# A change to a kernel

A Trainium2 kernel in raw Bass. Each change is traced through the code before it is run; then its result is given, and at the end why.

## The inputs

From the reference program:

~~~python
D_MODEL = 1024
BATCH = 1
SEQ = 512
DEPTH = 2
GRID_W = 64
CTX_LEN = 256
MIX_W = D_MODEL
DA_HEAD_DIM = 64
DA_W = MIX_W // 2
DA_HEADS = DA_W // (2 * DA_HEAD_DIM)
FN_W = MIX_W - DA_W
FN_GROUPS = 4
FN_GW = FN_W // FN_GROUPS
Q_BLOCK = 128
ROPE_THETA = 10000.0
ROPE_AXIS_DIM = DA_HEAD_DIM // 2
HY_FILTER_EMB = 33
HY_FILTER_HIDDEN = 64
HY_DECAY_TARGET = 1e-2
HY_FAST_DECAY = 0.3
HY_SLOW_DECAY = 1.5
FFN_HIDDEN = ((8 * D_MODEL // 3 + 127) // 128) * 128
N_MOD = 6
LN_EPS = 1e-5
F32 = jnp.float32
N_MIXERS = 2
N_HEADS = 8
HEAD_DIM = D_MODEL // N_HEADS
CHUNK = 64
N_GROUPS = 4
EXPERTS_PER_GROUP = 8
N_EXPERTS = N_GROUPS * EXPERTS_PER_GROUP
TOP_K = 2
D_EXPERT = D_MODEL // 2
MOE_BLOCK = 128
EPS = 1e-6
_drawn_inputs = setup_inputs
def setup_inputs(seed=0):
    out = dict(first_inputs(seed))
    for name, value in second_inputs(seed + 1).items():
        if name != "x":
            out[name + "_2"] = value
    return out
def setup_inputs(seed=0):
    import zlib
    import numpy as np
    out = dict(_drawn_inputs(seed))
    spreads = {}
    factors = {'ffn_conv_b': 3.782,
     'da_lam_q2': 2.94,
     'da_subln_g': 8.0,
     'hy_conv_b': 3.182,
     'hy_f_b1': 3.11,
     'hy_f_freq': 4.501,
     'ctx_2': 3.297,
     'c_ctx_2': 4.459,
     'onorm_a_2': 3.862}
    for name, (base, spread) in spreads.items():
        noise = np.random.default_rng([zlib.crc32(name.encode()), seed]).standard_normal(out[name].shape)
        drawn = base * np.exp(spread * noise) if base else spread * noise
        out[name] = jnp.asarray(drawn.astype(out[name].dtype))
    for name, factor in factors.items():
        out[name] = (out[name] * factor).astype(out[name].dtype)
    return out
~~~

## The kernel

This version passes the check below. Parts that the changes do not touch are left out, as marked.

~~~python
import math
from contextlib import ExitStack
import numpy as np
import concourse.bass as bass
from concourse import mybir
F32 = mybir.dt.float32
F32R = mybir.dt.float32r
I32 = mybir.dt.int32
U32 = mybir.dt.uint32
ALU = mybir.AluOpType
ACT = mybir.ActivationFunctionType
AX = mybir.AxisListType
ds = bass.ds
P = 128
D = 1024
KD = D // P
T = 512
TC = 256
# ... lines 19 to 25 left out
NT = T // P
NTC = TC // P
NTA = NT + NTC
KEYS = TC + T
# ... lines 30 to 33 left out
GRID_W = 64
# ... lines 35 to 56 left out
def _const_layout():
    at = 0
    for name, n in (("ident", P), ("ones", P), ("one_over_d", P), ("one_over_p", P), ("swap", P),
# ... lines 60 to 65 left out
def _constants():
# ... lines 67 to 71 left out
    put("ident", j == i)
    put("ones", 1.0)
    put("one_over_d", 1.0 / D)
# ... lines 75 to 108 left out
    out = {"const": c, "masks": masks, "rope": rope, "fm_cs": cs, "fm_l": fl, "hy_fwd": fwd,
           "hy_back": back, "hy_z": z, "hy_decay": decay}
    return {k: np.ascontiguousarray(v, dtype=np.float32) for k, v in out.items()}
class Core:
# ... lines 113 to 115 left out
        parts = (("fixed", 0, RING0), ("ring", RING0, W0), ("work", W0, ARENA))
# ... lines 117 to 119 left out
        self.ps = stack.enter_context(nc.psum_tensor("psum", [P, 8, 512], F32))
# ... lines 121 to 130 left out
    def shared(self, name, n):
        if name not in self.kept:
            self.kept[name] = [self.sem(name), 0]
        s, base = self.kept[name]
        self.kept[name][1] += n
        return s, base
# ... lines 137 to 142 left out
    def view(self, at, *dims):
        n = int(np.prod(dims))
        v = self.columns(at, n)
        if len(dims) == 1:
            return v
        names = "abcde"[:len(dims)]
        return v.rearrange(f"p ({' '.join(names)}) -> p {' '.join(names)}", **dict(zip(names[:-1], dims[:-1])))
# ... lines 150 to 153 left out
    def pair(self, bank, n):
        return self.ps.rearrange("p b n -> p (b n)")[:, 512 * bank:512 * bank + n]
    def const(self, name):
        a, n = _CONST_COLS[name]
        return self.columns(CONST0 + a, n)
# ... lines 159 to 179 left out
    def load_slab(self, sp, n):
        if n >= SLOTS:
            sp.wait_ge(self.slab_out[n % SLOTS], n // SLOTS)
        for (off, dims), src in self.slabs[n][0]:
            sp.dma_start(self.view(RING0 + (n % SLOTS) * SLOT + off, *dims), src)\
# ... lines 185 to 201 left out
class Stage:
    def __init__(self, core):
        self.c = core
    def tensor(self, pe): pass
    def scalar(self, act): pass
    def vector(self, dve): pass
    def gpsimd(self, pool): pass
    def sync(self, sp): pass
class Load(Stage):
# ... lines 211 to 213 left out
    def scalar(self, act):
        c, d = self.c, self.c.d
        act.dma_start(c.view(CONST0, NCONST), d["const"]).then_inc(self.loaded, 16)
# ... lines 217 to 233 left out
class Modulation(Stage):
    def __init__(self, core, layer, w, bias, cond, cond_ctx, acc=None, slabs=(0, 12)):
# ... lines 236 to 238 left out
        self.first, self.slabs = slabs[0], slabs[1] - slabs[0]
# ... lines 240 to 271 left out
    def tensor_slab(self, pe, s):
        c = self.c
        q = self.before(s)
        for i, (_, col) in enumerate(self.jobs[s]):
            pe.wait_ge(self.summed, self.base + q + i + 1)
            for j in range(4):
                ins = pe.matmul(c.ps[:, 7, col + j:col + j + 1], c.view(self.acc + 512 * ((q + i) % 4) + 128 * j, P),
                                c.const("ones")[:, 0:1], start=True, stop=True)
# ... lines 280 to 308 left out
        dve.tensor_tensor(v, v, self.c.pars(gain), ALU.mult)
class Norm(Stage):
    def __init__(self, core, src, dst, tokens, centre, scale, shift, scratch=None, after=None):
        super().__init__(core)
        self.scratch = W0 if scratch is None else scratch
# ... lines 314 to 329 stand in the diff
        self.next, self.first = stage, first
    def wait_tile(self, eng, k):
        if self.after:
            eng.wait_ge(self.tiles, self.after.tiles0 + k + 1)
    def early(self, pe, k):
        if self.centre:
            self.mean_tile(pe, k)
        else:
            self.var_tile(pe, k)
    def mean_tile(self, pe, k):
        self.wait_tile(pe, k)
        ins = pe.matmul(self.c.ps[:, 0, 0:self.t], self.c.const("one_over_d"), self.src[:, k, :],
                        start=(k == 0), stop=(k == KD - 1))
# ... lines 343 to 354 stand in the diff
        c = self.c
        began = self.after is not None and self.after.leads
        if self.centre and not began:
            for k in range(KD):
                self.mean_tile(pe, k)
# ... lines 360 to 387 stand in the diff
        return k if self.first else KD + k
    def square(self, act, k):
        if not self.centre:
            self.wait_tile(act, k)
        src = self.dst if self.centre else self.src
        act.activation(self.c.view(self.scratch + 512 * k, self.t), src[:, k, :], ACT.Square).then_inc(self.act, 1)
    def scalar(self, act):
        c, t = self.c, self.t
        if self.next and self.first:
            self.next.open_units(act)
        for k in range(KD):
            if self.centre:
                act.wait_ge(self.dve, self.dve0 + k + 1)
# ... lines 401 to 408 stand in the diff
            v = self.dst[:, k, :]
            if self.shift is None:
                ins = act.activation(v, v, ACT.Copy, scale=self.scale(k))
            else:
                ins = act.activation(v, v, ACT.Identity, scale=self.scale(k), bias=self.shift(k))
            ins.then_inc(self.tiles, 1)
            if self.next:
                act.wait_ge(self.tiles, self.tiles0 + k + 1)
                self.next.parts.lift(act, self.part(k))
    leads = False
UNITS = 3
# ... lines 420 to 423 left out
def three(c, pe, out, w_high, w_low, x_high, x_low, start, stop):
    for i, (w, x) in enumerate(((w_high, x_high), (w_high, x_low), (w_low, x_high))):
        ins = pe.matmul(out, c.rounded(w), c.rounded(x), start=(start and i == 0), stop=(stop and i == 2))
    return ins
class Parts:
    def __init__(self, core, src, src_high, count, units):
        self.c = core
        self.src = [(v[:, k, :], h[:, k, :]) for v, h in zip(src, src_high) for k in range(KD)]
        self.units = units
        self.raised, self.raised0 = core.shared("parts_raised", len(self.src))
        self.cut, self.cut0 = core.shared("parts_cut", len(self.src) + 1)
        self.made, self.made0 = core.shared("parts_high", count)
        self.low, self.low0 = core.shared("parts_low", count - 1)
    def unit_high(self, u):
        return self.units[u % len(self.units)]
    def open_high(self, act, first, second):
        high(self.c, act, self.unit_high(0), first).then_inc(self.made, 1)
        high(self.c, act, self.unit_high(1), second).then_inc(self.made, 1)
    def lift(self, act, q):
        v, v_high = self.src[q]
        high(self.c, act, v_high, v).then_inc(self.raised, 1)
    def open_low(self, dve, first):
        dve.wait_ge(self.made, self.made0 + 1)
        low(self.c, dve, first, self.unit_high(0)).then_inc(self.cut, 1)
    def lower(self, dve, q):
        v, v_high = self.src[q]
        dve.wait_ge(self.raised, self.raised0 + q + 1)
        low(self.c, dve, v, v_high).then_inc(self.cut, 1)
    def make_high(self, act, u, w, full, done):
        if full:
            act.wait_ge(full, done)
        high(self.c, act, self.unit_high(u), w).then_inc(self.made, 1)
    def make_low(self, pool, u, w):
        pool.wait_ge(self.made, self.made0 + u + 1)
        low(self.c, pool, w, self.unit_high(u)).then_inc(self.low, 1)
    def ready(self, pe, u):
        if u == 0:
            pe.wait_ge(self.cut, self.cut0 + 1)
        else:
# ... lines 463 to 468 stand in the diff
            if u == 0:
                self.ready_source(pe, k)
            x, x_high = self.src[k]
            ins = three(self.c, pe, out, self.unit_high(u)[:, k, :], w[:, k, :], x_high, x, k == 0, k == KD - 1)
        return ins
def unit_ring(core, at, n):
    return [core.view(at + KD * P * u, KD, P) for u in range(n)]
class Project(Stage):
    def __init__(self, core, w, src, gate, keep, room):
# ... lines 478 to 482 left out
        self.full, self.base = core.shared("tile_full", KD)
        self.parts = Parts(core, [src], [core.view(room, KD, T)], KD, unit_ring(core, room + KD * T, UNITS))
    def unit(self, m):
        return self.c.slot(self.n[m // 4], KD, 512)[:, :, P * (m % 4):P * (m % 4) + P]
    def tensor(self, pe):
        c = self.c
        for m in range(KD):
            self.parts.product(pe, c.ps[:, m, :], m, self.unit(m)).then_inc(self.full, 1)
# ... lines 491 to 496 left out
    def scalar(self, act):
        c = self.c
        c.arrived(act, self.n[0])
        self.parts.open_high(act, self.unit(0), self.unit(1))
        for k in range(KD):
            self.parts.lift(act, k)
        self.parts.make_high(act, 2, self.unit(2), None, 0)
        for m in range(UNITS, KD):
            if m == 4:
                c.arrived(act, self.n[1])
            self.parts.make_high(act, m, self.unit(m), self.full, self.base + m - UNITS + 1)
            if not self.norm.centre and m > UNITS:
                self.norm.square(act, m - UNITS - 1)
    def vector(self, dve):
        c = self.c
        self.parts.open_low(dve, self.unit(0))
        for k in range(KD):
            self.parts.lower(dve, k)
        for m in range(1, UNITS):
            self.parts.make_low(dve, m, self.unit(m))
# ... lines 517 to 519 left out
        for m in range(KD):
            if m + UNITS < KD:
                self.parts.make_low(dve, m + UNITS, self.unit(m + UNITS))
            dve.wait_ge(self.full, self.base + m + 1)
            dve.scalar_tensor_tensor(out=c.x[:, m, :], in0=c.ps[:, m, :], scalar=self.gate(m),
                                     in1=c.x[:, m, :], op0=ALU.mult, op1=ALU.add).then_inc(self.tiles, 1)
A_Q = W0
A_K = A_Q + HEADS * T
# ... lines 528 to 536 left out
A_MIX = H0
A_HIGH = A_P + 4 * T
A_UNIT = A_HIGH + KD * T
class AttentionIn(Stage):
    BESIDE = [2, 5, 8, 12, 14, 17, 19, 20]
    def __init__(self, core, side):
# ... lines 543 to 554 left out
        self.full, self.base = core.shared("tile_full", len(self.tiles))
        self.free, self.freed = core.shared("tile_used", len(self.tiles))
        self.h_high, self.hc_high = core.view(A_HIGH, KD, T), core.view(A_V + 512 * NTC, KD, TC)
        self.v_high = core.view(A_UNIT, KD, 512)
        self.parts = Parts(core, [core.h, core.hc], [self.h_high, self.hc_high], 16, unit_ring(core, A_UNIT, 4))
    def unit(self, u):
        w = self.c.slot(self.n["qkfv"[u // 4]], KD, 512)
        if u >= 12:
            return w[:, 2 * (u - 12):2 * (u - 12) + 2, :].rearrange("p k n -> p (k n)")
# ... lines 564 to 569 stand in the diff
    def tensor(self, pe):
        c = self.c
        def swap(r):
            pe.wait_ge(self.rope_in, r + 1)
            pe.matmul(c.ps[:, 4 + r % 2, :], c.const("swap"), c.view(A_RAW + 512 * (r % 2), T),
                      start=True, stop=True).then_inc(self.swapped, 1)
        for i, (kind, m) in enumerate(self.tiles):
# ... lines 577 to 580 left out
            if kind == "v":
                hi, lo, cols = ((self.hc_high, c.hc, slice(P * m, P * m + P)) if m < NTC else
                                (self.h_high, c.h, slice(P * (m - NTC), P * (m - NTC) + P)))
                for k in range(KD):
                    if m == 0 and k % 2 == 0:
                        self.parts.ready(pe, 12 + k // 2)
                    ins = three(c, pe, ps, hi[:, k, cols], lo[:, k, cols], self.v_high[:, k, :], w[:, k, :],
                                k == 0, k == KD - 1)
            else:
                u = {"q": 0, "k": 4, "kc": 4, "f": 8}[kind] + m
                x_high, x, n = (self.hc_high, c.hc, TC) if kind == "kc" else (self.h_high, c.h, T)
                self.parts.ready(pe, u)
                for k in range(KD):
                    if i == 0:
                        self.parts.ready_source(pe, k)
                    if (kind, m) == ("kc", 0):
                        self.parts.ready_source(pe, KD + k)
                    ins = three(c, pe, ps[:, 0:n], self.unit_high(u)[:, k, :], self.unit(u)[:, k, :],
                                x_high[:, k, :], x[:, k, :], k == 0, k == KD - 1)
            ins.then_inc(self.full, 1)
# ... lines 601 to 608 left out
    def gpsimd(self, pool):
        for u in range(1, 16):
            w, w_high = self.unit(u), self.unit_high(u)
            pool.wait_ge(self.parts.made, self.parts.made0 + u + 1)
            low(self.c, pool, w, w_high).then_inc(self.parts.low, 1)
    def scalar(self, act):
# ... lines 615 to 619 left out
        for u in range(2, 16):
            if u in (4, 8, 12):
                c.arrived(act, self.n["qkfv"[u // 4]])
            if u >= 4:
                act.wait_ge(self.full, self.base + (u - 4 if u < 8 else u) + 1)
            high(c, act, self.unit_high(u), self.unit(u)).then_inc(self.parts.made, 1)
    def vector(self, dve):
# ... lines 627 to 629 left out
        def rotate(r):
            m = r % 4
            dst = c.view(A_Q + T * m, T) if r < 4 else c.view(A_K + KEYS * m + TC, T)
# ... lines 633 to 635 left out
            dve.tensor_tensor(dst, c.view(A_RAW + 512 * (r % 2), T), cos, ALU.mult)
            dve.drain()
            dve.tensor_tensor(dst, dst, tmp, ALU.add)
        for i, (kind, m) in enumerate(self.tiles):
            dve.wait_ge(self.full, self.base + i + 1)
# ... lines 641 to 646 left out
            elif kind == "kc":
                dve.tensor_copy(c.view(A_K + KEYS * m, TC), ps[:, 0:TC]).then_inc(self.free, 1)
            elif kind == "v":
# ... lines 650 to 657 left out
class Attention(Stage):
# ... lines 659 to 700 left out
    def tensor(self, pe):
        c = self.c
        pe.wait_ge(self.lam_prod, 1)
        pe.matmul(c.ps[:, 7, 0:2], c.const("ones")[0:64, :], self.lamp[0:64, :], start=True, stop=True)\
# ... lines 705 to 707 left out
        for h in range(HEADS):
            for t in range(NT):
# ... lines 710 to 715 left out
                for kt in range(NTA):
                    ins = pe.transpose(c.ps[:, 4 + kt // 4, P * (kt % 4):P * (kt % 4) + P],
                                       self.e(i, 0)[:, P * kt:P * kt + P], c.const("ident"))
# ... lines 719 to 727 left out
            pe.matmul(c.ps[:, 7, :], c.const("one_over_p"), c.view(A_TMP, T), start=True, stop=True)\
                .then_inc(self.ms, 1)
    def scalar(self, act):
# ... lines 731 to 734 left out
        for h in range(HEADS):
# ... lines 736 to 747 left out
            act.activation(c.view(A_TMP + T, T), c.ps[:, 7, :], ACT.Sqrt, bias=c.eps(0)).then_inc(self.std, 1)
    def vector(self, dve):
# ... lines 750 to 760 left out
        for h in range(HEADS):
            for t in range(NT):
                i = NT * h + t
                dve.wait_ge(self.exp, i + 1)
                dve.reciprocal(self.sm, self.sm)
# ... lines 766 to 778 left out
            dve.reciprocal(rstd, rstd)
            dve.drain()
            dst = c.view(A_MIX + T * h, T)
            dve.tensor_tensor(dst, c.ps[:, 6, :], rstd, ALU.mult)
            dve.drain()
            dve.tensor_scalar(dst, dst, self.gain, None, ALU.mult).then_inc(self.out_used, 1)
class FourierMix(Stage):
    def __init__(self, core):
        super().__init__(core)
        self.table, self.full, self.free, self.done = (core.sem("fm_" + n) for n in ("table", "full", "free", "done"))
# ... lines 789 to 794 left out
    def tensor(self, pe):
        c = self.c
        pe.wait_ge(self.table, 32)
        for i in range(16):
# ... lines 799 to 801 left out
            pe.matmul(c.ps[:, i % 4, 0:256], c.view(A_F + T * g + P * t, P), self.cs, start=True, stop=True)\
                .then_inc(self.full, 1)
# ... lines 804 to 810 left out
    def vector(self, dve):
        c = self.c
        for i in range(16):
            g, t = i // NT, i % NT
            dve.wait_ge(self.full, i + 1)
# ... lines 816 to 819 left out
F_ACT = W0
# ... lines 821 to 829 left out
class FfnIn(Stage):
    def __init__(self, core, i, side):
# ... lines 832 to 845 left out
        self.full, self.full0 = core.shared("tile_full", 2 * NF)
        self.centre, self.centre0 = core.shared("tile_centre", 2 * NF)
        self.conv, self.conv0 = core.shared("tile_used", 2 * NF)
        self.gelu, self.gelu0 = core.shared("gelu", NF)
        self.parts = Parts(core, [core.h], [core.view(F_PARTS, KD, T)], 2 * NF, unit_ring(core, F_PARTS + KD * T, UNITS))
# ... lines 851 to 856 stand in the diff
    def tensor(self, pe):
        c = self.c
        for j, (s, q) in enumerate(self.tiles):
# ... lines 860 to 866 stand in the diff
            if q == 3:
                c.used(pe.drain(), n)
    def scalar(self, act):
        c, i = self.c, self.i
        def make_high(j, done):
            if j < 2 * NF:
                if j % 4 == 0:
                    c.arrived(act, self.n[j // 4])
                self.parts.make_high(act, j, self.unit(j), self.full if done else None, done)
        make_high(2, 0)
        for j, (s, q) in enumerate(self.tiles):
            m = 2 * s + q % 2 + NF * (q // 2)
            act.wait_ge(self.full, self.full0 + j + 1)
            make_high(j + UNITS, self.full0 + j + 1)
# ... lines 881 to 885 left out
            act.activation(buf, c.ps[:, j % 7, :], ACT.Identity, scale=c.par(f"ffn_conv_w{i}1", m),
                           bias=c.par(f"ffn_conv_b{i}", m)).then_inc(self.centre, 1)
            if q >= 2:
                a = 4 * s + q - 2
                act.wait_ge(self.conv, self.conv0 + a + 1)
                act.activation(c.view(F_ACT + T * (2 * s + q - 2), T), c.view(F_BUF + T * (q - 2), T), ACT.Gelu)\
# ... lines 892 to 898 stand in the diff
            m = 2 * s + q % 2 + NF * (q // 2)
            dve.wait_ge(self.centre, self.centre0 + j + 1)
            buf = c.view(F_BUF + T * q, T)
            ins = conv3(dve, buf, c.ps[:, j % 7, :], c.par(f"ffn_conv_w{i}0", m), c.par(f"ffn_conv_w{i}2", m), T)
            if q >= 2:
# ... lines 904 to 906 left out
                dst = c.view(F_ACT + T * g, T)
                ins = dve.tensor_tensor(dst, dst, buf, ALU.mult)
            ins.then_inc(self.conv, 1)
            if j + UNITS < 2 * NF:
                self.parts.make_low(dve, j + UNITS, self.unit(j + UNITS))
# ... lines 912 to 915 left out
class FfnOut(Stage):
    def __init__(self, core, i, gate):
# ... lines 918 to 922 left out
        self.full, self.base = core.shared("tile_full", KD)
# ... lines 924 to 930 left out
    def row_high(self, kt):
        return self.c.view(F_BUF + D * (kt % UNITS), D)
    def src(self, kt):
        return self.c.view(F_ACT + T * kt, T)
    def src_high(self, kt):
        return self.c.view(F_BUF + D * UNITS + T * (kt % UNITS), T)
    def tensor(self, pe):
        c = self.c
        for kt in range(NF):
            pe.wait_ge(self.cut, self.cut0 + kt + 1)
            pe.wait_ge(self.low, self.low0 + kt + 1)
            for m in range(KD):
                cols = slice(P * m, P * m + P)
                ins = three(c, pe, c.ps[:, m, :], self.row_high(kt)[:, cols], self.row(kt)[:, cols],
                            self.src_high(kt), self.src(kt), kt == 0, kt == NF - 1)
                if kt == NF - 1:
                    ins.then_inc(self.full, 1)
# ... lines 948 to 951 left out
    def scalar(self, act):
        c = self.c
        for kt in range(NF):
            if kt % 4 == 0:
                c.arrived(act, self.n[kt // 4])
            if kt >= UNITS:
                act.wait_ge(self.free, self.free0 + kt - UNITS + 1)
            high(c, act, self.row_high(kt), self.row(kt)).then_inc(self.made, 1)
            high(c, act, self.src_high(kt), self.src(kt)).then_inc(self.raised, 1)
    def vector(self, dve):
        c = self.c
        for kt in range(NF):
# ... lines 964 to 966 left out
            low(c, dve, self.src(kt), self.src_high(kt)).then_inc(self.cut, 1)
        dve.tensor_scalar(c.x, c.x, ALPHA, None, ALU.mult)
        dve.drain()
        for m in range(KD):
            dve.wait_ge(self.full, self.base + m + 1)
# ... lines 972 to 984 left out
class HyenaFilter(Stage):
# ... lines 986 to 1005 left out
        core.hy_norm = core.view(ADA0 + 256 - 16, KD)
# ... lines 1007 to 1029 left out
    def vector(self, dve):
# ... lines 1031 to 1048 left out
        for t in range(NT):
            for q in range(4):
                i = 4 * t + q
                dst = (self.hf if q < 2 else self.hb)[:, t, 512 * (q % 2):512 * (q % 2) + 512]
                dve.wait_ge(self.raw, i + 1)
                ins = dve.tensor_tensor(dst, c.ps[:, i % 4, :], self.decay[:, t, 512 * (q % 2):512 * (q % 2) + 512],
                                        ALU.mult)
                if t == 0 and q >= 2:
                    dve.drain()
                    ins = dve.memset(dst[0:1, :], 0.0)
# ... lines 1059 to 1070 left out
        dve.reciprocal(c.hy_norm, c.ps[:, 7, 0:KD])
# ... lines 1072 to 1075 left out
    def tensor(self, pe):
# ... lines 1077 to 1091 left out
        for m in range(KD):
            for t in range(NT):
                ins = pe.matmul(c.ps[:, 7, m:m + 1], self.absum[:, t, P * m:P * m + P], c.const("ones")[:, 0:1],
# ... lines 1095 to 1097 left out
        for j in range(16):
# ... lines 1099 to 1101 left out
            src = self.hf if part == 0 else self.hb
            for t in range(NT):
                ins = pe.matmul(c.ps[:, j % 4, :], self.tab[:, part, t, P * f:P * f + P],
                                src[:, t, 512 * half:512 * half + 512], start=(t == 0), stop=(t == NT - 1))
            ins.then_inc(self.spec, 1)
        pe.wait_ge(self.spec_out, 16)
class HyenaIn(Stage):
    def __init__(self, core, side):
# ... lines 1110 to 1120 left out
        self.full, self.full0 = core.shared("tile_full", 24)
        self.centre, self.centre0 = core.shared("tile_centre", 24)
        self.conv, self.conv0 = core.shared("tile_used", 24)
        self.parts = Parts(core, [core.h], [core.view(Y_TAB, KD, T)], 24, unit_ring(core, HC0, 2))
    def unit(self, j):
        return self.c.slot(self.n[j // 4], KD, 512)[:, :, P * (j % 4):P * (j % 4) + P]
    def dst(self, j):
        c = self.c
        if j < 8:
            return c.view(Y_HB + T * j, T)
# ... lines 1131 to 1136 stand in the diff
    def tensor(self, pe):
        c = self.c
        for j, m in enumerate(self.order):
# ... lines 1140 to 1146 stand in the diff
                self.side.tensor_slab(pe, j // 2 - 2)
        for s in (10, 11):
            self.side.tensor_slab(pe, s)
    def scalar(self, act):
        c = self.c
        for j, m in enumerate(self.order):
            act.wait_ge(self.full, self.full0 + j + 1)
            if j + 2 < 24:
                if (j + 2) % 4 == 0:
                    c.arrived(act, self.n[(j + 2) // 4])
                self.parts.make_high(act, j + 2, self.unit(j + 2), None, 0)
            if 10 <= j < 16:
                act.wait_ge(self.conv, self.conv0 + j - 1)
            act.activation(self.dst(j), c.ps[:, j % 7, :], ACT.Identity, scale=c.par("hy_conv_w1", m),
                           bias=c.par("hy_conv_b", m)).then_inc(self.centre, 1)
    def gpsimd(self, pool):
        for j in range(1, 24):
            self.parts.make_low(pool, j, self.unit(j))
    def vector(self, dve):
        c = self.c
        self.side.vector_slab(dve, 0)
        for j, m in enumerate(self.order):
            dve.wait_ge(self.centre, self.centre0 + j + 1)
            ins = conv3(dve, self.dst(j), c.ps[:, j % 7, :], c.par("hy_conv_w0", m), c.par("hy_conv_w2", m), T)
            if 8 <= j < 16:
                dve.drain()
                x1 = self.dst(j - 8)
                ins = dve.tensor_tensor(x1, x1, self.dst(j), ALU.mult)
# ... lines 1175 to 1178 left out
class HyenaConv(Stage):
# ... lines 1180 to 1187 left out
        core.mix = self.x0
# ... lines 1189 to 1192 left out
    def tensor(self, pe):
        c = self.c
        for i in range(8):
# ... lines 1196 to 1198 left out
            for m in range(4):
                ins = pe.transpose(c.ps[:, i % 4, P * m:P * m + P], self.v[:, 4 * half + m, P * t:P * t + P],
                                   c.const("ident"))
# ... lines 1202 to 1256 left out
class ShortConv(Stage):
    def __init__(self, core):
        super().__init__(core)
        w = core.d["w_in_b_2"][0]
        self.order = [m for part in (1, 2, 0) for m in range(8 * part, 8 * part + 8)]
        self.n = [core.slab(k_slab(w, P * self.order[4 * s], P * self.order[4 * s] + 512)) for s in range(6)]
        self.full, self.full0 = core.shared("tile_full", 24)
        self.free, self.free0 = core.shared("tile_used", 24)
# ... lines 1265 to 1270 stand in the diff
    def tensor(self, pe):
        c = self.c
# ... lines 1273 to 1279 stand in the diff
        c = self.c
        self.parts.make_high(act, 2, self.unit(2), None, 0)
        for j in range(UNITS, 24):
            if j % 4 == 0:
                c.arrived(act, self.n[j // 4])
            self.parts.make_high(act, j, self.unit(j), self.full, self.full0 + j - UNITS + 1)
# ... lines 1286 to 1292 stand in the diff
            ps = c.ps[:, j % 8, :]
            u, y = c.view(B_U + T * m, T), c.view(B_Y + T * m, T)
            if j + UNITS < 24:
                self.parts.make_low(dve, j + UNITS, self.unit(j + UNITS))
            dve.wait_ge(self.full, self.full0 + j + 1)
# ... lines 1298 to 1307 left out
            for tap, name in ((-1, "conv_b0"), (1, "conv_b2")):
                dve.drain()
                if m < 4:
                    uv = u.rearrange("p (r g) -> p r g", r=rows)
                    yv = y.rearrange("p (r g) -> p r g", r=rows)
                    src = uv[:, :, 0:GRID_W - 1] if tap < 0 else uv[:, :, 1:GRID_W]
                    dst = yv[:, :, 1:GRID_W] if tap < 0 else yv[:, :, 0:GRID_W - 1]
                else:
                    src = u[:, 0:T - GRID_W] if tap < 0 else u[:, GRID_W:T]
                    dst = y[:, GRID_W:T] if tap < 0 else y[:, 0:T - GRID_W]
                dve.scalar_tensor_tensor(out=dst, in0=src, scalar=c.par(name, m), in1=dst,
# ... lines 1319 to 1342 left out
class DeltaGates(Stage):
    def __init__(self, core):
        super().__init__(core)
        self.n = core.slab(k_slab(core.d["w_in_a_2"][0], 4 * D, 4 * D + 32))
        (self.rows, self.full, self.sigmoid, self.shifted, self.soft, self.gate, self.summed) = (
            core.sem("gate_" + n) for n in ("rows", "full", "sigmoid", "shifted", "soft", "gate", "summed"))
# ... lines 1349 to 1352 left out
    def tensor(self, pe):
# ... lines 1354 to 1356 left out
        for t in range(NTA):
            for k in range(KD):
                src = c.hc[:, k, P * t:P * t + P] if t < NTC else c.h[:, k, P * (t - NTC):P * (t - NTC) + P]
                ins = pe.matmul(c.ps[:, 0, 32 * t:32 * t + 32], src, w[:, k, :], start=(k == 0), stop=(k == KD - 1))
        ins.then_inc(self.full, 1)
        c.used(pe.drain(), self.n)
        pe.wait_ge(self.gate, 1)
        pe.matmul(c.ps[:, 1, 0:96], c.const("cum_f"), c.view(G_G, 96), start=True, stop=True)
        pe.matmul(c.ps[:, 2, 0:96], c.const("cum_b"), c.view(G_G, 96), start=True, stop=True).then_inc(self.summed, 1)
    def scalar(self, act):
# ... lines 1367 to 1372 left out
        act.wait_ge(self.full, 1)
# ... lines 1374 to 1381 left out
    def vector(self, dve):
        c = self.c
        def row(v):
            return v.unsqueeze(1).to_broadcast([P, NTA, 16])
# ... lines 1386 to 1399 left out
class DeltaHeads(Stage):
    PER = {"slab": 64, "full": 6, "centre": 5, "conv": 5, "silu": 5, "square": 3, "sumsq": 4,
           "std": 2, "root": 2, "unit": 2, "turned": 2, "turned_out": 2, "cols": 2, "rows": 2, "grown": 2, "tt": 2, "eg": 1,
# ... lines 1403 to 1405 left out
    def __init__(self, core):
# ... lines 1407 to 1419 left out
        self.root = v(G_MIX + KD * T + T, 14)
        core.mix = v(G_MIX, KD, T)
        self.before = len(core.slabs)
        slots = [RING0 + SLOT * ((self.before + i) % SLOTS) for i in range(SLOTS)]
        self.slab_high = v(slots[1], 4, KD, P)
        self.src = {False: (v(slots[2], KD, T), core.h, T), True: (v(slots[3], KD, TC), core.hc, TC)}
# ... lines 1426 to 1443 left out
    def pool_head(self, pool, h):
# ... lines 1445 to 1450 left out
        def grown(l):
            last = P - 1 if l == 0 else 0
# ... lines 1453 to 1455 left out
            pool.tensor_copy(self.gl[:, l, :], g.rearrange("p (t n) -> p t n", n=P)[:, :, last])
        def mask(l):
            m = self.c.view(G_MASK + P * (7 * l + 1), P).unsqueeze(1).to_broadcast([P, NTA, P])
# ... lines 1459 to 1474 left out
        for l in range(2):
            beta = self.beta[:, l, :].unsqueeze(2).to_broadcast([P, NTA, P])
# ... lines 1477 to 1486 left out
    def wait_mixed(self, eng, h, name, n):
        first = {"cols": 1, "square": 2, "sumsq": 2, "std": 1, "root": 1}[name]
# ... lines 1489 to 1495 left out
    def sync(self, sp):
# ... lines 1497 to 1506 left out
        with sp.Fori(0, DHEADS - 1) as h:
            self.wait(sp, h, "full", 6)
            load(h + 1)
        self.wait(sp, DHEADS - 1, "full", 6)
# ... lines 1511 to 1519 left out
    def vector(self, dve):
        for q, (x_high, x, _) in enumerate(self.src.values()):
            for k in range(KD):
                dve.wait_ge(self.raised, self.raised0 + KD * q + k + 1)
                low(self.c, dve, x[:, k, :], x_high[:, k, :]).then_inc(self.cut, 1)
# ... lines 1525 to 1528 left out
        self.unit(dve, 0, 0)
# ... lines 1530 to 1532 left out
    def scalar(self, act):
        for part in range(4):
            self.weight_high(act, 0, part)
        for x_high, x, _ in self.src.values():
            for k in range(KD):
                high(self.c, act, x_high[:, k, :], x[:, k, :]).then_inc(self.raised, 1)
# ... lines 1539 to 1546 left out
    def project(self, pe, h, i, ks):
        c = self.c
        part, ctx = self.TILES[i]
        x_high, x, n = self.src[ctx]
        first = isinstance(h, int)
# ... lines 1552 to 1555 left out
        for k in ks:
            if first and i < 2:
                pe.wait_ge(self.cut, self.cut0 + (KD if ctx else 0) + k + 1)
            ins = three(c, pe, c.ps[:, 4 + i % 4, 0:n], self.slab_high[:, part, k, :], self.slab_dst()[:, part, k, :],
                        x_high[:, k, :], x[:, k, :], k == 0, k == KD - 1)
        if ks[-1] == KD - 1:
            ins.then_inc(self.s["full"], 1)
    def lengths(self, pe, h, squares, roots):
        c, ident = self.c, self.c.const("ident")
# ... lines 1565 to 1571 left out
        pe.wait_ge(self.s["root"], roots + 1)
# ... lines 1573 to 1583 left out
    def turn_keys(self, pe, h):
        self.wait(pe, h, "unit", 2)
# ... lines 1586 to 1594 left out
    def evacuate(self, act, h, i):
# ... lines 1596 to 1599 left out
        self.wait(act, h, "full", i + 1)
        if i < 5:
            act.activation(self.dest(i), c.ps[:, 4 + i % 4, 0:TC if ctx else T], ACT.Copy, scale=self.col(1, part))\
                .then_inc(s["centre"], 1)
# ... lines 1604 to 1608 left out
    def convolve(self, dve, h, i):
        part, ctx = self.TILES[i]
        self.wait(dve, h, "centre", i + 1)
# ... lines 1612 to 1622 left out
    def roots(self, act, sums, bank, cols):
        act.wait_ge(self.s["sumsq"], sums + 1)
        n = cols.stop - cols.start
        act.activation(self.root[:, cols], self.c.ps[:, bank, 0:n], ACT.Sqrt, bias=self.c.eps(1)).then_inc(self.s["std"], 1)
    def invert(self, dve, std, cols):
        dve.wait_ge(self.s["std"], std + 1)
        dve.reciprocal(self.root[:, cols], self.root[:, cols])
        dve.drain().then_inc(self.s["root"], 1)
    def unit(self, dve, sums, std):
        c = self.c
        self.invert(dve, std, slice(0, NTA + NT))
        dve.wait_ge(self.s["sumsq"], sums + 2)
        for v, rows, scale in ((self.k, c.pair(6, KEYS), 1.0), (self.q, c.ps[:, 4, :], P ** -0.5)):
            dve.scalar_tensor_tensor(out=v, in0=v, scalar=scale, in1=rows, op0=ALU.mult, op1=ALU.mult)\
                .then_inc(self.s["unit"], 1)
    def tensor_head(self, pe, h, more):
        c, s = self.c, self.s
        ident = c.const("ident")
# ... lines 1641 to 1652 left out
        self.wait(pe, h, "unit", 2)
# ... lines 1654 to 1682 left out
        def update(v, l):
            TT, A = self.lane(l, L_TT, NTA, P), self.lane(l, L_A, NTA, P)
            self.wait(pe, h, "a_out", 2 * l + 1 if v == 1 else 4 * v - 3 + l)
            for t in range(NTA):
# ... lines 1687 to 1689 left out
                ins = pe.matmul(c.pair(4 * l + 2, KEYS)[:, cols], A[:, t, :], TT[:, t, :], start=False, stop=True,
                                skip_group_check=True)
# ... lines 1692 to 1747 left out
        self.wait_mixed(pe, h, "root", 2 if more else 1)
        for t in range(NT):
            ins = pe.matmul(c.ps[:, 2, P * t:P * t + P], self.root[:, NTA + NT + t:NTA + NT + t + 1].to_broadcast([P, P]),
                            ident, start=True, stop=True)
# ... lines 1752 to 1816 left out
    def vector_head(self, dve, h, more):
        c, s = self.c, self.s
        for dst, src in ((self.g, G_G), (self.beta, G_BETA), (self.gcum, G_GC)):
# ... lines 1820 to 1830 left out
        ident = c.const("ident").unsqueeze(1).to_broadcast([P, NTA, P])
# ... lines 1832 to 1834 left out
        def decayed(l):
            last = P - 1 if l == 0 else 0
# ... lines 1837 to 1964 left out
        self.both = new(NT, EXPERTS)
# ... lines 1966 to 2130 left out
class Experts(Stage):
# ... lines 2132 to 2160 left out
        first = eng.value_load(self.plan_first[0:1, BLOCKS:BLOCKS + 1], min_val=3, max_val=BLOCKS // 2 - 1)
# ... lines 2162 to 2164 left out
    def unit_high(self, o, u):
        at = (6 * (o + self.i) + u) % self.DEEP
        return self.c.view(M_HI + SLOT // 2 * at, SLOT // 2)
# ... lines 2168 to 2174 left out
    def sync(self, sp):
        sp.wait_ge(self.c.stage_end, 4 * self.number)
        first, more = self.steps(sp)
        def load(step, i, o, j, fresh=False, after=None):
# ... lines 2179 to 2184 left out
            src = (self.w1, self.w3, self.w2)[j][ds(e, 1)].rearrange("a (k p) n -> p (a k) n", p=P)
            sp.dma_start(self.slot(s, *((KD, 512) if j < 2 else (4, D))), src).then_inc(self.w_in[s], 16)
# ... lines 2187 to 2236 left out
        first, more = self.steps(pool)
# ... lines 2238 to 2262 left out
    def tensor(self, pe):
        c = self.c
        ident = c.const("ident")
        first, more = self.steps(pe)
# ... lines 2267 to 2331 left out
    def scalar(self, act):
        c = self.c
        first, more = self.steps(act)
        def make_high(i, o, u):
# ... lines 2336 to 2340 left out
            act.activation(c.rounded(self.unit_high(o, u)), self.unit_raw(o, u), ACT.Copy).then_inc(self.made, 1)
# ... lines 2342 to 2393 left out
    def vector(self, dve):
        c = self.c
        first, more = self.steps(dve)
        def make_low(i, o, u):
            dve.wait_ge(self.made, self.units(i, o, u))
            low(c, dve, self.unit_raw(o, u), self.unit_high(o, u)).then_inc(self.low, 1)
        def product(i, o):
            dve.wait_ge(self.silu, 2 * i + (o + 2))
            self.wait_units(dve, i, o, 3)
            dve.wait_ge(self.hturned, 2 * i + (o + 1))
            dve.tensor_tensor(self.hh, self.s_sb, c.ps[:, 3, :], ALU.mult).then_inc(self.prod, 1)
# ... lines 2405 to 2512 left out
        before = add(Norm(c, c.x, c.h, T, True, g(i, 1), g(i, 0), scratch=Y_HF if i else W0), joined=True)
# ... lines 2514 to 2568 left out
        core = Core(nc, d, stack)
# ... lines 2570 to 2661 left out
~~~

## The check

Each version is built for the chip and then run in the instruction-level simulator with its race detector on. The run must end, and the outputs must be finite and agree with the reference within bounds. A version can fail by a data race, a semaphore race, a deadlock, NaN or inf, wrong values, a read of memory that it has not written, or a refusal by the build. The simulator fills memory that was never written with NaN and refuses most reads of bytes that still belong to an earlier tile.

## Change 1, to the kernel above

~~~diff
--- before.py
+++ after.py
@@ -314,16 +314,16 @@
         self.src, self.dst, self.t, self.centre = src, dst, tokens, centre
         self.scale, self.shift = scale, shift
         self.after, self.next = after, None
-        self.pe, self.pe0 = core.shared("norm_pe", 3 if centre else 2)
+        self.pe, self.pe0 = core.shared("norm_pe", 2 if centre else 1)
         self.dve, self.dve0 = core.shared("norm_dve", (KD if centre else 0) + 1 + KD)
         self.act, self.act0 = core.shared("norm_act", KD + 1)
         if centre:
             self.mean_done, self.dve_inv = self.pe0 + 1, self.dve0 + KD + 1
         else:
             self.mean_done, self.dve_inv = None, self.dve0 + 1
-        self.rows_done = self.pe0 + (3 if centre else 2)
+        self.var_done = self.pe0 + (2 if centre else 1)
         self.tiles, self.tiles0 = core.shared("x_tile", KD)
-        self.root = core.view(self.scratch + 512 * KD, NT)
+        self.root = core.view(self.scratch + 512 * KD, tokens)
         self.bank = 1 if centre else 0
         self.behind = 1 if centre else UNITS + 1
     def follow(self, stage, first):
@@ -343,12 +343,9 @@
         if k == KD - 1:
             ins.then_inc(self.pe, 1)
     def var_tile(self, pe, k):
-        n = self.t // P
         pe.wait_ge(self.act, self.act0 + k + 1)
-        for b in range(n):
-            ins = pe.matmul(self.c.ps[:, self.bank, b:b + 1], self.c.view(self.scratch + 512 * k + P * b, P),
-                            self.c.const("one_over_d")[:, 0:1], start=(k + b == 0), stop=(k == KD - 1),
-                            skip_group_check=True)
+        ins = pe.matmul(self.c.ps[:, self.bank, 0:self.t], self.c.const("one_over_d"),
+                        self.c.view(self.scratch + 512 * k, self.t), start=(k == 0), stop=(k == KD - 1))
         if k == KD - 1:
             ins.then_inc(self.pe, 1)
     def tensor(self, pe):
@@ -360,28 +357,24 @@
         if self.centre or not began:
             for k in range(KD):
                 self.var_tile(pe, k)
-        pe.wait_ge(self.dve, self.dve_inv)
-        for b in range(self.t // P):
-            ins = pe.matmul(c.ps[:, 2, P * b:P * b + P], self.root[:, b:b + 1].to_broadcast([P, P]), c.const("ident"),
-                            start=True, stop=True)
-        ins.then_inc(self.pe, 1)
+        pe.wait_ge(self.act, self.act0 + KD + 1)
     def vector(self, dve):
         c, t = self.c, self.t
-        if self.next and self.first:
-            self.next.parts.open_low(dve, self.next.unit(0))
         if self.centre:
             dve.wait_ge(self.pe, self.mean_done)
             for k in range(KD):
                 dve.tensor_tensor(self.dst[:, k, :], self.src[:, k, :], c.ps[:, 0, 0:t], ALU.subtract)\
                     .then_inc(self.dve, 1)
+        if self.next and self.first:
+            self.next.parts.open_low(dve, self.next.unit(0))
+            self.next.second_low(dve)
         dve.wait_ge(self.act, self.act0 + KD + 1)
-        dve.reciprocal(self.root[:, 0:t // P], self.root[:, 0:t // P])
+        dve.reciprocal(self.root, self.root)
         dve.drain().then_inc(self.dve, 1)
         src = self.dst if self.centre else self.src
-        dve.wait_ge(self.pe, self.rows_done)
         for k in range(KD + 2):
             if k < KD:
-                dve.tensor_tensor(self.dst[:, k, :], src[:, k, :], c.ps[:, 2, 0:t], ALU.mult).then_inc(self.dve, 1)
+                dve.tensor_tensor(self.dst[:, k, :], src[:, k, :], self.root, ALU.mult).then_inc(self.dve, 1)
             if self.next and k >= 2:
                 self.next.parts.lower(dve, self.part(k - 2))
     def part(self, k):
@@ -401,8 +394,8 @@
                 self.square(act, k)
             elif self.after is None or not self.after.leads or k >= KD - UNITS - 1:
                 self.square(act, k)
-        act.wait_ge(self.pe, self.rows_done - 1)
-        act.activation(self.root[:, 0:t // P], c.ps[:, self.bank, 0:t // P], ACT.Sqrt,
+        act.wait_ge(self.pe, self.var_done)
+        act.activation(self.root, c.ps[:, self.bank, 0:t], ACT.Sqrt,
                        bias=c.eps(0 if self.centre else 1)).then_inc(self.act, 1)
         for k in range(KD):
             act.wait_ge(self.dve, self.dve_inv + k + 1)
@@ -463,6 +456,16 @@
             pe.wait_ge(self.low, self.low0 + u)
     def ready_source(self, pe, q):
         pe.wait_ge(self.cut, self.cut0 + q + 2)
+    def first_two(self, pe, outs, ws):
+        self.ready(pe, 0)
+        self.ready(pe, 1)
+        last = []
+        for k in range(KD):
+            self.ready_source(pe, k)
+            x, x_high = self.src[k]
+            last = [three(self.c, pe, outs[u], self.unit_high(u)[:, k, :], ws[u][:, k, :], x_high, x,
+                          k == 0, k == KD - 1) for u in range(2)]
+        return last
     def product(self, pe, out, u, w):
         self.ready(pe, u)
         for k in range(KD):
@@ -564,6 +567,8 @@
         return w[:, :, P * (u % 4):P * (u % 4) + P]
     def unit_high(self, u):
         return self.parts.unit_high(u).rearrange("p k n -> p (k n)") if u >= 12 else self.parts.unit_high(u)
+    def second_low(self, dve):
+        pass
     def open_units(self, act):
         self.c.arrived(act, self.n["q"])
         self.parts.open_high(act, self.unit(0), self.unit(1))
@@ -851,6 +856,8 @@
     def unit(self, j):
         s, q = self.tiles[j]
         return self.c.slot(self.n[s], 2, KD, 256)[:, q // 2, :, P * (q % 2):P * (q % 2) + P]
+    def second_low(self, dve):
+        self.parts.make_low(dve, 1, self.unit(1))
     def open_units(self, act):
         self.c.arrived(act, self.n[0])
         self.parts.open_high(act, self.unit(0), self.unit(1))
@@ -860,7 +867,12 @@
             n = self.n[s]
             if j >= 7:
                 pe.wait_ge(self.conv, self.conv0 + j - 6)
-            self.parts.product(pe, c.ps[:, j % 7, :], j, self.unit(j)).then_inc(self.full, 1)
+            if j == 0:
+                zero, one = self.parts.first_two(pe, (c.ps[:, 0, :], c.ps[:, 1, :]), (self.unit(0), self.unit(1)))
+                zero.then_inc(self.full, 1)
+                one.then_inc(self.full, 1)
+            elif j > 1:
+                self.parts.product(pe, c.ps[:, j % 7, :], j, self.unit(j)).then_inc(self.full, 1)
             if q == 2 and s:
                 for q_side in ([0] if s == 1 else []) + self.beside[s - 1]:
                     self.side.tensor_slab(pe, q_side)
@@ -892,7 +904,7 @@
                     .then_inc(self.gelu, 1)
     def vector(self, dve):
         c, i = self.c, self.i
-        for j in range(1, UNITS):
+        for j in range(2, UNITS):
             self.parts.make_low(dve, j, self.unit(j))
         self.side.vector_slab(dve, 0)
         for j, (s, q) in enumerate(self.tiles):
@@ -1131,6 +1143,8 @@
         if j < 16:
             return c.view(Y_BUF + T * (j % 2), T)
         return c.view(Y_HF + T * (j - 16), T)
+    def second_low(self, dve):
+        pass
     def open_units(self, act):
         self.c.arrived(act, self.n[0])
         self.parts.open_high(act, self.unit(0), self.unit(1))
@@ -1140,7 +1154,12 @@
             n = self.n[j // 4]
             if j >= 7:
                 pe.wait_ge(self.conv, self.conv0 + j - 6)
-            self.parts.product(pe, c.ps[:, j % 7, :], j, self.unit(j)).then_inc(self.full, 1)
+            if j == 0:
+                zero, one = self.parts.first_two(pe, (c.ps[:, 0, :], c.ps[:, 1, :]), (self.unit(0), self.unit(1)))
+                zero.then_inc(self.full, 1)
+                one.then_inc(self.full, 1)
+            elif j > 1:
+                self.parts.product(pe, c.ps[:, j % 7, :], j, self.unit(j)).then_inc(self.full, 1)
             if j % 4 == 3:
                 c.used(pe.drain(), n)
             if j % 2 == 0 and j >= 4:
@@ -1265,6 +1284,8 @@
         self.parts = Parts(core, [core.h], [core.view(B_END, KD, T)], 24, unit_ring(core, B_END + KD * T, UNITS))
     def unit(self, j):
         return self.c.slot(self.n[j // 4], KD, 512)[:, :, P * (j % 4):P * (j % 4) + P]
+    def second_low(self, dve):
+        self.parts.make_low(dve, 1, self.unit(1))
     def open_units(self, act):
         self.c.arrived(act, self.n[0])
         self.parts.open_high(act, self.unit(0), self.unit(1))
@@ -1273,7 +1294,12 @@
         for j, m in enumerate(self.order):
             if j >= 8:
                 pe.wait_ge(self.free, self.free0 + j - 7)
-            self.parts.product(pe, c.ps[:, j % 8, :], j, self.unit(j)).then_inc(self.full, 1)
+            if j == 0:
+                zero, one = self.parts.first_two(pe, (c.ps[:, 0, :], c.ps[:, 1, :]), (self.unit(0), self.unit(1)))
+                zero.then_inc(self.full, 1)
+                one.then_inc(self.full, 1)
+            elif j > 1:
+                self.parts.product(pe, c.ps[:, j % 8, :], j, self.unit(j)).then_inc(self.full, 1)
             if j % 4 == 3:
                 c.used(pe.drain(), self.n[j // 4])
     def scalar(self, act):
@@ -1286,7 +1312,7 @@
     def vector(self, dve):
         c = self.c
         rows = T // GRID_W
-        for j in range(1, UNITS):
+        for j in range(2, UNITS):
             self.parts.make_low(dve, j, self.unit(j))
         for j in range(24):
             m = j % 8
~~~

### Trace

1. The diff in order.
- Norm counts: `norm_pe` reserves 2 or 1 instead of 3 or 2, `rows_done` becomes `var_done`, and `root` grows from 4 to `tokens` columns.
- `var_tile`: one matmul of `one_over_d` by the squares into bank 1 (centre) or bank 0.
- Norm PE tail: the spread into bank 2 goes, and a wait on `norm_act` comes in.
- Norm DVE: `open_low` moves behind the subtractions, `second_low` is added, and the products read `root`.
- Norm ACT: Sqrt covers all tokens.
- Parts: new `first_two`.
- AttentionIn and HyenaIn get an empty `second_low`. FfnIn and ShortConv get a real one, and their DVE loops start at 2.
- FfnIn, HyenaIn and ShortConv join tiles 0 and 1 through `first_two`.

2. Does the new variance have the same value? The old form put the squares as lhsT, one column of 1/D as rhs, giving one token per partition, and later spread it by identity. The new form has lhsT `one_over_d` [128,128] and rhs squares [128,t]. The result is [128,t], and every partition holds the sum over features divided by D. With `start=(k == 0)` and `stop=(k == KD - 1)`, it is 512 fp32, exactly one 2 KiB bank; TC gives 256 columns. Per the Trainium skill's PSUM page, the first matmul clears the bits and overwrites, and the rest accumulate. `skip_group_check` is no longer needed because only one group is open in the bank. The value holds.

3. Semaphore counts of Norm.
- Centre: `norm_pe` gets mean (+1) and variance (+1), which makes 2, and `var_done = pe0 + 2`. `mean_done = pe0 + 1` still fits.
- Not centre: one increment, `var_done = pe0 + 1`.
- `norm_dve`, centre: 8 subtractions, 1 drain, 8 products = 17 = KD + 1 + KD. `dve_inv = dve0 + 9` is the drain, and ACT waits for `dve_inv + k + 1`, which is product k.
- `norm_act`: 8 squares and 1 Sqrt = KD + 1. PE and DVE both wait for this value.
No count is left over for the next user of the shared names.

4. Can PE overwrite a bank still being read? After Norm, PE may write banks 0 and 1 at once. Bank 1 was read by Sqrt, and `pe.wait_ge(self.act, self.act0 + KD + 1)` follows that. Bank 0 in the centre case was read by the 8 subtractions. ACT's square k waits `dve0 + k + 1`, so the Sqrt increment comes after all of them. Without centring, Sqrt itself is the bank 0 reader. Bank 2 is no longer used by the Norm. Inside Project, `early` writes bank 0 only after tile k's wait (`wait_tile`, or through the square), so DVE has finished with bank 0 from tile 0. The wider output stays in that same bank.

5. Is `root` ordered? Sqrt writes it, DVE waits for KD + 1, inverts in place, and drains before the products. The drain matters, since the skill's VectorE page warns of stale same-engine reads. A second Norm's Sqrt could rewrite `root` while the first Norm's products read it. ACT's last loop waits for `dve_inv + 8` before it leaves, so all readers have finished. Similarly, ACT has waited for `var_done` before the next Norm's squares, so PE has read the scratch.

6. Where do the extra columns lie? With scratch W0 the range is W0+4096 to W0+4608, formerly to W0+4100.
- AttentionIn: A_Q takes 2048 columns and A_K 4·768 = 3072, so A_K spans 2048 to 5120. DVE writes A_K only after the Norm.
- FfnIn: F_ACT starts at W0. The gelu writes follow tile results, and NF = 22 rows of 512 reach 11264. PE cannot issue tile 0 until the lowered sources exist, and those follow the products.
- ShortConv: B_U and B_Y are written after `full`.
- Hyena: scratch is Y_HF, so the range is Y_HF+4096 to Y_HF+4608. The filter's hf holds NT·1024 = 4096 columns there. What follows it is in unprinted lines. If it were Y_HB, `dst(j)` writes it only after tile 0, hence after all products. If it were Y_TAB, `lift` on ACT would write it while DVE still reads `root` for later k. The printed lines do not decide this, nor where G_MASK lies during the Delta Norms.

7. Does moving `open_low` block anything? ACT's `open_units` comes first in its Norm and increments `made` twice without needing DVE. DVE subtracts on `mean_done`, then waits `made0 + 1`, then `made0 + 2` in `second_low`. PE's mean and variance need neither `cut` nor `low`. `cut` still counts 1, then the sources from 2 on. No cycle follows.

8. Who lowers unit 1 exactly once? FfnIn and ShortConv do so in `second_low`, and their later loop makes unit 2 (`range(2, 3)`). HyenaIn's pool runs `range(1, 24)` and AttentionIn's pool `range(1, 16)`, and their `second_low` is empty. `low` reaches `low0 + 1` for unit 1 in all cases. The slab is present because `open_high` follows `c.arrived`.

9. `first_two` by hand. `ready(0)` waits `cut0 + 1` and `ready(1)` waits `low0 + 1`. Trip k = 0 waits `cut0 + 2` and writes three products in bank 0 and three in bank 1, starting each. Trip 3 waits `cut0 + 5` and accumulates. Trip 7 waits `cut0 + 9`, which is 1 + 8 increments, and stops both. Could two open groups clear each other's bits? They sit in different banks, and `first_mm` clears only its own bank. The list from trip 7 returns the last matmul of each, so `full` gets +1 and +1 in tile order. The skill's TensorE page says matmuls complete in program order. Tile j = 1 issues no third increment because of `elif j > 1`.

10. Reuse of the high units. HyenaIn has two: ACT at j = 0 waits `full0 + 1`, then `make_high(2)` overwrites unit_high(0). The increment is on bank 0's final matmul, the last reader of unit 0; the three after it read unit 1. At j = 1 it waits `full0 + 2` before overwriting unit_high(1), and PE had waited for pool's low of unit 1. FfnIn and ShortConv use `j - UNITS + 1`: unit 3 waits for `full0 + 1`, which also holds. The bank ring is 0, 1, then 2 to 6 (or 7), with the old waits from 7 (or 8). In FfnIn, slab 0 is released at q == 3, after tile 1. HyenaIn and ShortConv release at j = 3.

11. Operand legality. The product has two SBUF inputs, both starting at partition 0, and Sqrt reads one PSUM bank. The DVE mean subtraction still has a single PSUM input.

12. Weighing. Counts, banks, accumulation and the joined tiles all close. The riskiest new access is DVE's read of the widened `root`, closed by the Sqrt increment, the drain and ACT's product waits; its placement after Y_HF stays undecided by the printed layout. The forecast is that the version passes, with a data race as the main residual.

Verdict before the run: it passes the check (chance of passing: 77 in 100).

### Result

The version passed the check. It also gave the right result on a Trainium2 chip.

## Why change 1 passed

A near version failed with a data race:

~~~text
PsumBankConflict: PSUM bank conflict (core 0): PE WRITE(psum) and the earlier Activation READ(psum) both use PSUM bank 1, partitions 0-31, and nothing orders them: the earlier instruction is Activation instruction #41 and engine PE is only synchronized with Activation instructions through #40.
Prior Instruction I-11264 : ACT Activation wait:S[norm_pe]>=4 out=[dt.float32@work_set+4096:[[24338, 128], [1, 256]]] in=[dt.float32@psum_set+512:[[4096, 128], [1, 256]], dt.float32@fixed_set+1024:[[12478, 128], [1, 1]], 1, 0] func=ActivationFunctionType.Sqrt  update:S[norm_act]++1
[cut]
~~~

From that version to this one:

~~~diff
--- before.py
+++ after.py
@@ -358,4 +358,5 @@
             for k in range(KD):
                 self.var_tile(pe, k)
+        pe.wait_ge(self.act, self.act0 + KD + 1)
     def vector(self, dve):
         c, t = self.c, self.t
~~~

The diff removes the spread into bank 2, and with it `pe.wait_ge(self.dve, self.dve_inv)`. That wait had also ordered PE after Sqrt, because DVE's inversion follows Sqrt. `var_tile` waits only for the squares, so by itself it does not order PE behind ACT's read of the variance bank. The added `pe.wait_ge(self.act, self.act0 + KD + 1)` restores the order before PE leaves the Norm.

The near version lacks exactly this line. Its message names an Activation Sqrt that reads 256 columns of bank 1 and waits `S[norm_pe]>=4`. With two increments per centred Norm, that fits the second Norm, the context one. PE is known to be past Activation #40 only, and the Sqrt is #41. The PE instruction is not named. Likely it is an early AttentionIn product: its first q tiles need only `h`, whose parts are lowered by the first Norm, so `cut` does not hold them behind the context Sqrt.

The rule comes from the message: a PE write and an ACT read of one PSUM bank in the same 32-partition quadrant must be ordered. The Trainium skill's PSUM page agrees, and says that such an overlap raises `PSUM_COLLISION` on trn2. The near version on a chip: not run.

In `first_two`, banks 0 and 1 are separate, so neither group clears the other's bits.

The trace in hindsight. The forecast was right. Step 4 decided it: it found the bank 1 reader and the wait that follows it, though it did not trace the joined context Norm into AttentionIn, where the near version likely broke.

Step 6 is false in "PE cannot issue tile 0 until the lowered sources exist, and those follow the products". `lower` for source 0 runs at k = 2, after three of the eight products, and PE can start at `cut0 + 2`. Only the completion of tile 0 needs all eight sources.

Step 6 also left the place after Y_HF and G_MASK open on left-out lines. The pass shows no fault there in the simulator, and the chip run gave the right result. Step 12 ranked the widened `root` above the bank wait that the near version shows to be essential.

To carry over. When a change removes a PE step that waited on DVE, check which ACT read of PSUM that wait also ordered, and whether the next stage's PE writes can start on inputs made by an earlier Norm.
